# A change to a kernel

A Trainium2 kernel in raw Bass. Each change is traced through the code before it is run; then its result is given, and at the end why.

## The inputs

From the reference program:

~~~python
D_MODEL = 1024
BATCH = 1
SEQ = 512
DEPTH = 2
N_A_LAYERS = DEPTH // 2
N_B_LAYERS = DEPTH - N_A_LAYERS
HEAD_DIM = 64
MIX_WIDTH = D_MODEL
MEM_HEADS = 4
MEM_WIDTH = MEM_HEADS * HEAD_DIM
MAIN_WIDTH = MIX_WIDTH - MEM_WIDTH
CHUNK = 128
A_GROUPS = 6
A_GROUP_DIM = MAIN_WIDTH // A_GROUPS
FOX_HEADS = MAIN_WIDTH // HEAD_DIM
Q_BLOCK = 128
N_MEM = 256
D_FF = -(-8 * D_MODEL // (3 * 256)) * 256
RMS_EPS = 1e-6
LN_EPS = 1e-5
FORGET_BIAS = 4.0
DEPTH_2 = 1
GRID_W = 64
CTX_LEN = 256
RWKV_WIDTH = 512
RWKV_HEAD = 64
RWKV_HEADS = RWKV_WIDTH // RWKV_HEAD
DECAY_LORA = 32
AAA_LORA = 32
GATE_LORA = 96
DIFF_WIDTH = D_MODEL - RWKV_WIDTH
DIFF_HEAD = 64
DIFF_HEADS = DIFF_WIDTH // (2 * DIFF_HEAD)
D_FF_2 = 2816
CONV_W = 3
ROPE_THETA = 10000.0
NORM_EPS = 1e-6
LN_X_EPS = 64e-5
SUBLN_EPS = 1e-5
ATTN_SCALE = DIFF_HEAD ** -0.5
RWKV_COLS = 3 * RWKV_WIDTH + DECAY_LORA + AAA_LORA + GATE_LORA
DIFF_QK = DIFF_HEADS * 2 * DIFF_HEAD
DIFF_V = DIFF_HEADS * 2 * DIFF_HEAD
def setup_inputs(seed=0):
    out = dict(first_inputs(seed))
    for name, value in second_inputs(seed + 1).items():
        if name != "x":
            out[name + "_2"] = value
    return out
def setup_inputs(seed=0):
    import zlib
    import numpy as np
    out = dict(_drawn_inputs(seed))
    spreads = {}
    factors = {'ln_mem': 5.145,
     'ln_v_b': 5.96,
     'b_forget': 28.248,
     'b_mod_2': 3.492,
     'g_pre_mix_2': 6.924,
     'g_post_mix_2': 8.0,
     'g_pre_ffn_2': 5.818,
     'g_post_ffn_2': 8.0,
     'w2_fwd_2': 43.373,
     'a0_fwd_2': 8.0,
     'a2_fwd_2': 5.32,
     'w2_bwd_2': 41.506,
     'a0_bwd_2': 8.0,
     'a2_bwd_2': 5.351,
     'k_a_2': 2.724,
     'r_k_2': 3.559,
     'ln_x_w_2': 200.0,
     'ln_x_b_2': 200.0,
     'lam_q1_2': 8.0,
     'lam_k1_2': 8.0,
     'lam_q2_2': 39.027,
     'lam_k2_2': 8.0,
     'subln_w_2': 200.0,
     'ffn_conv_b_2': 8.0,
     'ln_shared': 5.384,
     'c_ctx_2': 2.803,
     'w0_fwd_2': 6.923,
     'w0_bwd_2': 6.378,
     'k_k_2': 44.321}
    for name, (base, spread) in spreads.items():
        noise = np.random.default_rng([zlib.crc32(name.encode()), seed]).standard_normal(out[name].shape)
        drawn = base * np.exp(spread * noise) if base else spread * noise
        out[name] = jnp.asarray(drawn.astype(out[name].dtype))
    for name, factor in factors.items():
        out[name] = (out[name] * factor).astype(out[name].dtype)
    return out
~~~

## The kernel

This version passes the check below. Parts that the changes do not touch are left out, as marked.

~~~python
from contextlib import ExitStack
import numpy as np
import concourse.bass as bass
from concourse import mybir
F32 = mybir.dt.float32
ALU = mybir.AluOpType
ACT = mybir.ActivationFunctionType
AX_X = mybir.AxisListType.X
P = 128
D = 1024
KD = D // P
S = 512
NM = 256
# ... lines 14 to 16 left out
MAIN = 768
HEAD = 64
# ... lines 19 to 21 left out
NEG = -1e30
# ... lines 23 to 31 left out
O_SML = O_MOD + 256
O_ARENA = O_SML + 256
WORDS = 53100
# ... lines 35 to 50 left out
        self.eng, self.sem, self.count, self.per, self.i, self.k = eng, sem, 0, 0, None, 0
    def link(self, ins):
        ins.then_inc(self.sem, 1)
        if self.i is None:
            self.count += 1
            self.eng.wait_ge(self.sem, self.count)
        else:
            self.k += 1
            self.eng.wait_ge(self.sem, self.i * self.per + (self.count + self.k))
# ... lines 60 to 92 left out
def view(M, off, *dims):
    n = int(np.prod(dims))
    v = M[:, off:off + n]
    if len(dims) == 1:
        return v
    names = "abcde"[:len(dims)]
    return v.rearrange("p (" + " ".join(names) + ") -> p " + " ".join(names),
                       **{c: d for c, d in zip(names[1:], dims[1:])})
# ... lines 101 to 103 left out
A_XTOK = O_ARENA
A_MTOK = O_ARENA + 2 * KD * S
A_CTOK = A_MTOK + 2 * D
A_ROWS = WORDS - 2048 - 12 + 1024
def input_turns(k):
    M = k.M
# ... lines 110 to 113 left out
    M = k.M
    out = []
    for off, dst in ((A_MTOK, O_MEM), (A_CTOK, O_CTX)):
# ... lines 117 to 121 left out
def load_rows(k, eng, which):
    rows = view(k.M, A_ROWS, 4, P)
    eng.wait_ge(k.rows_clear, 1)
    for n, (t, r, cnt, c0, width, src) in enumerate(k.row_sources.values()):
        if n % 2 == which:
            eng.dma_start(rows[r:r + cnt, t, c0:c0 + width], src).then_inc(k.rows_in, 16)
def turn_tensor(k, pe, bank, blocks):
    for j, b in enumerate(blocks):
        mm = pe.transpose(bank[:, j * P:(j + 1) * P], b, k.ident)
    mm.then_inc(k.turned, 1)
def input_phase(k, norm):
    def sync(k, sp):
        M, a = k.M, k.a
# ... lines 135 to 147 stand in the diff
                pe.wait_ge(k.turn_read, n - 3)
            turn_tensor(k, pe, k.bank[n % 4], blocks)
        pre_sum_tensor(k, pe, norm, range(KD))
        spread_tensor(k, pe, norm)
    def vector(k, dve):
        dve.memset(k.eps, RMS_EPS)
        dve.memset(view(k.M, A_ROWS, 512), 0.0).then_inc(k.rows_clear, 1)
        for n, (_, dst) in enumerate(input_turns(k)):
            dve.wait_ge(k.turned, n + 1)
            dve.tensor_copy(dst, k.bank[n % 4][:, :]).then_inc(k.turn_read, 1)
# ... lines 158 to 177 left out
        self.before, k.outs = k.outs, k.outs + KD * len(outs)
# ... lines 179 to 210 left out
    for gain, dst, shift in j.outs:
# ... lines 212 to 221 left out
        mm = pe.matmul(out[r, :], k.means[:, 0:32], sq[:, t * P:(t + 1) * P], start=start, stop=stop)
# ... lines 223 to 225 left out
        mm = pe.matmul(out[:, t * P:(t + 1) * P], k.ident[:, 32 * t:32 * t + 1].broadcast_to([P, P]), root, start=True, stop=True)
# ... lines 227 to 235 left out
TMP_BANK, POST_BANK, PRE_BANK, SUM_BANK = 0, 1, 6, 7
# ... lines 237 to 247 left out
def post_square_scalar(k, act, j, n, src):
    if n >= 3:
        act.wait_ge(j.added, (KD - 3) * j.nth + n - 2)
    dst = j.acc if n == 0 else j.sq[:, (n - 1) % 2, :]
# ... lines 252 to 263 left out
        mm = column_sums(k, pe, j.sums, j.sq[:, (n - 1) % 2, :], False, n == KD - 1)
# ... lines 265 to 267 left out
    act.activation(j.root, j.sums, ACT.Sqrt, bias=k.eps).then_inc(j.rooted, 1)
# ... lines 269 to 274 left out
def update_vector(k, dve, j):
    own = k.bank[TMP_BANK]
# ... lines 277 to 313 left out
        self.before, k.outs = k.outs, k.outs + KD * len(outs)
# ... lines 315 to 330 left out
        mm = column_sums(k, pe, j.sums, j.sq[:, c % SQUARES, :], c == 0, c == KD - 1)
# ... lines 332 to 334 left out
    for gain, dst, shift in j.outs:
# ... lines 336 to 340 left out
    for gain, dst, shift in j.outs:
# ... lines 342 to 346 left out
class Phase:
    soft = False
    first_scalar = None
    def __init__(self, name, sync=None, tensor=None, vector=None, scalar=None, pool=None):
        self.name, self.sync, self.tensor, self.vector, self.scalar, self.pool = name, sync, tensor, vector, scalar, pool
    def steps(self, engine):
        step = {"sync": self.sync, "tensor": self.tensor, "vector": self.vector, "scalar": self.scalar, "pool": self.pool}[engine]
        return step if isinstance(step, list) else [step] if step else []
    def done(self, engine):
        return [step for step in self.steps(engine) if step]
def block_feature(pe, bank, w, c0, m, rhs, kc, k0=0, start=True, stop=True):
    for q in range(kc):
        mm = pe.matmul(bank, w[:, q, c0:c0 + m], rhs(k0 + q), start=start and q == 0, stop=stop and q == kc - 1)
    return mm
def settle(k, pe, phase):
    for other, s in k.phase_end.items():
        if other != "tensor":
            pe.wait_ge(s, k.phase_index[phase] + 1)
# ... lines 365 to 368 left out
    def block(self, k, pe, bank, w, rhs, settled=True):
# ... lines 370 to 377 left out
        mm = pe.matmul(bank, act_chunk(q), w[:, q, :], start=q == 0, stop=q == kc - 1)
    return mm
def build(nc, a, out, stop=None, consts=None):
    k = Kit()
    k.a = a
    with ExitStack() as ctx:
        k.M = ctx.enter_context(nc.sbuf_tensor("sbuf", [P, WORDS], F32))
        k.psum = ctx.enter_context(nc.psum_tensor("psum", [P, 8 * 512], F32))
        k.bank = [k.psum[:, 512 * i:512 * (i + 1)] for i in range(8)]
        names = []
        def sem(name):
            names.append(name)
            return ctx.enter_context(nc.semaphore(name))
        k.sem = sem
        M = k.M
        k.ident = M[:, O_CST:O_CST + P]
        k.means = M[:, O_CST + P:O_CST + 2 * P]
        k.causal = M[:, O_CST + 2 * P:O_CST + 3 * P]
        k.lower = M[:, O_CST + 3 * P:O_CST + 4 * P]
        k.H = view(M, O_H, KD, S)
        k.memT = view(M, O_MEM, KD, NM)
# ... lines 399 to 405 stand in the diff
        k.norm_sems = {s: sem(f"norm_{s}") for s in NORM_SIGNALS}
        k.post_sems = {s: sem(f"post_{s}") for s in POST_SIGNALS}
        k.pre_sems = {s: sem(f"pre_{s}") for s in PRE_SIGNALS}
        k.pres, k.shifts = 0, 0
        k.attention, k.out_read = None, None
# ... lines 411 to 414 left out
        k.phase_end = {e: sem(f"phase_end_{e}") for e in ("tensor", "vector", "scalar", "pool")}
        k.row_sources = {}
        for t, rows in enumerate(ROWS):
            r = 0
            for name, n in rows:
# ... lines 420 to 430 left out
                    k.row_sources["rwkv_al_taps"] = (t, r, n, 64, 32, a["rwkv_conv_2"][0, :, 1568:1600])
                else:
                    src, w = a["rwkv_conv_2"][0, :, 1600:1696], 96
# ... lines 434 to 439 stand in the diff
        k.phase_index = {p.name: n for n, p in enumerate(phases)}
        block = ctx.enter_context(nc.Block())
        def boundary(eng, me, n):
            eng.drain().then_inc(k.phase_end[me], 1)
            for other, s in k.phase_end.items():
# ... lines 445 to 479 left out
A_A = O_ARENA
A_B = A_A + KD * S
A_MIX = A_B + KD * S
A_Y = A_MIX + KD * S
A_HID = A_Y + KD * S
A_SCR = A_HID + KF * S
A_TMP = A_SCR + 6 * S
assert A_TMP + 4 * S <= WORDS
assert A_TMP + 1024 <= A_ROWS and A_ROWS + 512 <= WORDS and A_MTOK == A_MIX
A_MN = A_HID
A_KM = A_MN + KD * NM
A_VM = A_KM + 2 * NM
A_QM = A_VM + 2 * NM
A_V = A_QM + 2 * S
A_K = A_V + 4 * MAIN
assert A_K + 6 * S <= A_SCR
A_Q = A_Y
A_NEGC = A_Y + 6 * S
# ... lines 498 to 505 stand in the diff
    def tensor(k, pe):
        spread_tensor(k, pe, post)
# ... lines 508 to 536 left out
    def pool(k, pool):
        update_pool(k, pool, post)
    return Phase(name, sync=fills.sync if fills else None, tensor=tensor, scalar=scalar, vector=vector, pool=pool)
# ... lines 540 to 548 left out
def mem_projection(k, L):
    t0 = k.plan
    k.plan += 2
    MN, KM, VM = view(k.M, A_MN, KD, NM) if L == 0 else k.memT, view(k.M, A_KM, 2, NM), view(k.M, A_VM, 2, NM)
# ... lines 553 to 556 left out
    def keys(k, pe):
        wk = k.pe_stream.take(KD, 256)
        for b in range(2):
            block_feature(pe, k.bank[2 + b][:, :NM], wk, b * P, P, lambda q: MN[:, q, :], KD).then_inc(k.half_done, 1)
    def values(k, pe):
        wv = k.pe_stream.take(KD, 256)
        for t in range(2):
            block_token(pe, k.bank[4 + t][:, :NM], lambda q: MN[:, q, t * P:(t + 1) * P], wv, KD).then_inc(k.half_done, 1)
    def vector(k, dve):
# ... lines 566 to 572 stand in the diff
    steps[at_step:at_step] = other.done("tensor")
    def each(name, parts):
        return (lambda k, eng: [step(k, eng) for step in parts]) if parts else None
    return Phase(phase.name, sync=each("sync", other.done("sync") + phase.done("sync")), tensor=steps,
# ... lines 577 to 581 left out
def input_projection_a(k, aside, lead):
    t0 = k.plan
    k.plan += 7
    M = k.M
    A, U, V, QM = view(M, A_A, KD, S), view(M, A_B, 6, S), view(M, A_V, 4, MAIN), view(M, A_QM, 2, S)
    T = view(M, A_K, 4, 4, N2)
    turned = [T[:, n] for n in range(4)]
# ... lines 589 to 596 left out
    units = [Unit(2, [A], turned, first, feature(U, 4))]
    units += [Unit(3 + c, [A], turned, first, token(c), True) for c in range(3)] + [Unit(6, [A], turned, first, feature(QM, 0))]
    seven = Seven(k, t0, units, A_SCR, A_SCR + 2048)
    def sync(k, sp):
        load_columns(k, w, 0, 1024)
        sp.dma_start(view(M, A_MTOK, 2, D), k.a["mem"][0].rearrange("(t p) d -> p t d", p=P)).then_inc(k.mem_in, 16)
        sp.dma_start(view(M, A_CTOK, 2, D), k.a["ctx_2"][0].rearrange("(t p) d -> p t d", p=P)).then_inc(k.ctx_in, 16)
# ... lines 604 to 681 left out
def spatial_prepare(k):
    M = k.M
    V, WS, BC = view(M, A_V, 4, MAIN), view(M, A_WS, 12, P), view(M, A_BC, 3, MAIN)
    turned, st = k.sem("ws_turned"), k.sem("v_stats")
# ... lines 686 to 717 left out
def spatial_gate(k):
    M = k.M
    V, WS, BC, U, MIX = (view(M, A_V, 4, MAIN), view(M, A_WS, 12, P), view(M, A_BC, 3, MAIN), view(M, A_B, 6, S),
# ... lines 721 to 731 left out
    def vector(k, dve):
        for g in range(6):
            dve.wait_ge(mixed, g + 1)
            bias = BC[:, 2:3, g * P:(g + 1) * P].broadcast_to([P, 4, P])
# ... lines 736 to 739 left out
            dve.tensor_tensor(MIX[:, g, :], MIX[:, g, :], U[:, g, :], ALU.mult)
    return Phase("spatial_gate", tensor=tensor, vector=vector)
ATTENTION_SIGNALS = ("scored", "maxed", "raised", "ready", "turned", "copied", "halved", "valued", "inverted", "spread",
                     "spread_read", "taken")
def attention_output(k, L, w, post, between=None):
    M = k.M
    if k.attention is None:
        k.attention = {x: k.sem(f"attention_{x}") for x in ATTENTION_SIGNALS}
        k.attention_count = {x: 0 for x in ATTENTION_SIGNALS}
# ... lines 749 to 755 stand in the diff
    u0, c0, f0 = k.attention_count["copied"], k.attention_count["valued"], k.attention_count["halved"]
    for x, n in (("scored", 2 * N), ("maxed", 2 * N), ("raised", 2 * N), ("turned", 2 * N), ("copied", N), ("halved", NF),
                 ("valued", pairs), ("inverted", pairs), ("spread", pairs), ("spread_read", pairs), ("taken", pairs)):
        k.attention_count[x] += n
    by_head = lambda n, h: 2 * (u0 + n) + h + 1
    by_unit = lambda n: u0 + n + 1
    by_pair = lambda c: c0 + c + 1
    t0 = k.plan
    k.plan += 4
    k.out_read = k.out_read or k.sem("out_projection_read")
    read, r0 = k.out_read, KD * (post.nth // 2)
# ... lines 767 to 777 stand in the diff
    def raised_rows(n, h):
        return PR[:, 2 * (n % 2) + h, :keys(n)]
    def turned_keys(n, h):
        return k.bank[4 + h][:, :keys(n)] if n < NF else k.bank[6][:, NM * h:NM * h + NM]
    def weights(c, h, j):
        return PT[:, c % 2, 4 * h + j, :] if c < fox else PTM[:, c - fox, 2 * h + j, :]
    def value(c, h, j):
        head = 2 * (c if c < fox else c - fox) + h
        return (V if c < fox else VM)[:, j, head * HEAD:(head + 1) * HEAD]
# ... lines 787 to 794 stand in the diff
            if n >= 2:
                pe.wait_ge(raised, by_head(n - 2, 1))
        elif n > NF:
            pe.wait_ge(raised, by_head(n - 1, 1))
        elif fox:
            pe.wait_ge(copied, by_unit(n - 1))
            pe.wait_ge(halved, f0 + n)
        for h in range(2):
# ... lines 803 to 821 stand in the diff
            if n % 4 == 0 and c > fox:
                pe.wait_ge(spread_read, by_pair(c - 1))
            elif n > NF:
                pe.wait_ge(copied, by_unit(n - 1))
            elif fox:
                pe.wait_ge(taken, by_pair(c - 1))
        for h in range(2):
            pe.wait_ge(raised, by_head(n, h))
            if 1 <= n < NF:
# ... lines 831 to 834 left out
    def values(pe, c):
        pe.wait_ge(copied, by_unit(4 * c + 3))
        if c < fox:
            pe.wait_ge(halved, f0 + 4 * c + 4)
        if c == fox and fox:
            pe.wait_ge(spread_read, by_pair(c - 1))
        elif c >= 1:
            pe.wait_ge(taken, by_pair(c - 1))
        n = 4 if c < fox else 2
        for j in range(n):
            q0 = j * P if c < fox else 0
            for h in range(2):
                mm = pe.matmul(product_bank(c)[half(h), q0:], value(c, h, j), weights(c, h, j)[:, q0:], start=j == 0, stop=j == n - 1)
        mm.then_inc(valued, 1)
        pe.wait_ge(inverted, by_pair(c))
        if 1 <= c < fox:
            pe.wait_ge(spread_read, by_pair(c - 1))
        for i in range(4):
            for h in range(2):
                mm = pe.matmul(spread_bank(c)[half(h), i * P:(i + 1) * P],
                               scale[:, 2 * (c % 2) + h, i:i + 1].broadcast_to([P, HEAD]), k.ident, start=True, stop=True)
        mm.then_inc(spread, 1)
    def tensor(k, pe):
# ... lines 858 to 898 left out
        values(pe, pairs - 1)
# ... lines 900 to 905 left out
                block(b, q)
        post_sum_tensor(k, pe, post)
    def vector(k, dve):
# ... lines 909 to 917 stand in the diff
            if c >= 2:
                dve.wait_ge(valued, by_pair(c - 2))
            dve.tensor_copy(PT[:, c % 2, 4:4 + i + 1, i * P:(i + 1) * P],
                            turned_keys(n, 1).rearrange("p (j q) -> p j q", q=P)).then_inc(halved, 1)
        def invert(c):
            dve.wait_ge(raised, by_head(4 * c + 3, 1))
            rows = slice(2 * (c % 2), 2 * (c % 2) + 2)
            if c >= 2:
                dve.wait_ge(spread, by_pair(c - 2))
            dve.reciprocal(scale[:, rows, :], total[:, rows, :]).then_inc(inverted, 1)
        def take(c):
            dve.wait_ge(spread_read, by_pair(c))
            dve.wait_ge(valued, by_pair(c))
            dve.tensor_tensor(out(c), product_bank(c), SP[:, c % 2, :], ALU.mult).then_inc(taken, 1)
# ... lines 932 to 947 left out
        for b in range(KD):
            dve.wait_ge(k.half_done, 2 * t0 + b + 1)
            dve.tensor_copy(Y[:, b, :], bank_of(b)).then_inc(read, 1)
            if b >= 1:
                post_add_vector(k, dve, post, b - 1)
    def scalar(k, act):
        def power(n):
            c, i = units[n]
            for h in range(2):
                u = 2 * (n % 2) + h
# ... lines 958 to 964 stand in the diff
            act.wait_ge(turned, by_head(n, 0 if n < NF else 1))
            if c < fox:
                if c >= 2:
                    act.wait_ge(valued, by_pair(c - 2))
                dst, src = PT[:, c % 2, 0:i + 1, i * P:(i + 1) * P], turned_keys(n, 0)
            else:
                if fox:
                    act.wait_ge(valued, by_pair(fox - 2))
                dst, src = PTM[:, c - fox, :, i * P:(i + 1) * P], k.bank[6]
            act.activation(dst, src.rearrange("p (j q) -> p j q", q=P), ACT.Copy).then_inc(copied, 1)
        def read_spread(c):
# ... lines 976 to 978 left out
            act.activation(SP[:, c % 2, :], spread_bank(c), ACT.Copy).then_inc(spread_read, 1)
        load_power_table(k, act)
        for n in range(N):
# ... lines 982 to 985 left out
            if n < NF and i == 1 and c >= 1:
                read_spread(c - 1)
            elif n + 1 == NF:
                copy(n)
                read_spread(c)
            elif n > NF and i == 0:
                read_spread(c - 1)
        copy(N - 1)
        read_spread(pairs - 1)
        load_root_table(k, act)
# ... lines 996 to 1002 stand in the diff
class Seven:
    def __init__(self, k, t0, units, scratch, copies, width=S // 2):
        self.t0, self.units, self.base = t0, units, k.sevens
        k.sevens += len(units)
        self.product, self.sum, self.copied, self.added, self.inputs = (k.seven[x] for x in SEVEN_SIGNALS)
        self.S, self.CP = view(k.M, scratch, 2, 2, 512), view(k.M, copies, 3, width)
        self.width = width
        self.half_done, self.k = k.half_done, k
    def quarters(self, u):
        w = self.k.slot((self.t0 + self.units[u].tile) % SLOTS, KD, 256)
# ... lines 1013 to 1018 left out
    def wait_product(self, eng, u, p):
        if p == 3:
            eng.wait_ge(self.half_done, 2 * (self.t0 + self.units[u].tile + 1))
# ... lines 1022 to 1104 left out
class Unit:
    def __init__(self, tile, x, turned, inputs, out, by_token=False):
        self.tile, self.inputs, self.out, self.by_token = tile, inputs, out, by_token
        self.parts, self.turned = token_quarters(x), turned
    def moving(self, p):
        B11, B12, B21, B22 = self.parts
        T1, T2, T3, T4 = self.turned
        own = {6: T2, 5: T1, 7: T3, 4: T4}
# ... lines 1113 to 1115 left out
def token_quarters(x):
# ... lines 1117 to 1126 left out
    top, low = slice(0, 4), slice(4, 8)
    return part(top, 0, total // 2), part(top, total // 2, total), part(low, 0, total // 2), part(low, total // 2, total)
def input_projection_b(k, lead):
    t0 = k.plan
    k.plan += 11
    M = k.M
    A, B = view(M, A_A, KD, S), view(M, A_B, KD, S)
    Q, K, V, QM, NEGC = view(M, A_Q, 6, S), view(M, A_K, 6, S), view(M, A_V, 4, MAIN), view(M, A_QM, 2, S), view(M, A_NEGC, S)
# ... lines 1135 to 1138 left out
    Z, E, R = NEGC[0:12, :], view(M, A_SCR, S)[0:12, :], view(M, A_SCR + S, S)[0:12, :]
# ... lines 1140 to 1145 left out
    units = [Unit(2, [B], TB, first + 1, feature(K, 4))]
    units += [Unit(3 + c, [B], TB, first + 1, token(c), True) for c in range(3)]
    units += [Unit(7 + c, [A], TA, first + 2, feature(Q, 2 * c)) for c in range(3)] + [Unit(10, [A], TA, first + 2, feature(QM, 0))]
    seven = Seven(k, t0, units, A_MN, A_SP)
    FORGET = 3
    def sync(k, sp):
        load_columns(k, wkv, 0, 1536)
        sp.dma_start(k.bf, k.a["b_forget"].rearrange("(h o) -> h o", o=1)).then_inc(k.bf_in, 16)
# ... lines 1154 to 1160 stand in the diff
                wt = k.pe_stream.take(KD, 256)
            if h == 0:
                lead.block(k, pe, k.bank[0], wt, lambda q: B[:, q, :], settled=False)
# ... lines 1164 to 1176 left out
    def scalar(k, act):
        for h in range(4):
            act.wait_ge(k.half_done, 2 * t0 + h + 1)
            act.activation(K[:, h, :], k.bank[h], ACT.Copy).then_inc(read, 1)
        for u in range(len(units)):
            seven.copy(act, u)
            if u == FORGET + 1:
                act.wait_ge(k.half_done, 2 * (t0 + 7))
                act.activation(Z, k.bank[7][0:12, :], ACT.Copy).then_inc(read, 1)
            if u == FORGET + 2:
                act.wait_ge(logged, 1)
                k.act.link(act.activation(E, E, ACT.Exp, scale=-1.0))
                act.activation(E, E, ACT.Ln, bias=1.0).then_inc(logged, 1)
# ... lines 1190 to 1215 left out
    return Phase("input_projection_b", sync=sync, tensor=tensor, scalar=scalar, vector=vector)
# ... lines 1217 to 1246 left out
def ffn_up(k, name, nth, w1, w2, c1, c2, lead, conv=None, aside=None):
    t0 = k.plan
    k.plan += 2 * UNITS
    M, s, gate = k.M, k.up, 1 if conv else 0
    A, HID = view(M, A_A, KD, S), view(M, A_HID, KF, S)
# ... lines 1252 to 1256 left out
    B = (A[:, 0:4, 0:N2], A[:, 0:4, N2:S], A[:, 4:8, 0:N2], A[:, 4:8, N2:S])
# ... lines 1258 to 1265 left out
    copied = lambda u, t: 2 * (nth * UNITS + u) + t + 1
# ... lines 1267 to 1334 left out
    def conv_scalar(k, act):
        for u in range(UNITS):
# ... lines 1337 to 1339 left out
            for n, b in enumerate((1, 0)):
                for t in range(2):
                    act.wait_ge(s["added"], added(u, ("c21", "c12")[n], t))
                    act.activation(conv_out(u, t, b), CT[:, t, b, :], ACT.Identity, scale=vec(u, b, t, "tap1"),
                                   bias=vec(u, b, t, "bias")).then_inc(s["centred"], 1)
# ... lines 1345 to 1452 left out
def ffn_down(k, name, nth, w, post, up, aside=None):
    t0 = k.plan
    k.plan += 16
    M, s, G = k.M, k.down, KD // 2
    Y = view(M, A_Y, KD, S)
# ... lines 1458 to 1460 left out
    B, TH = hidden_quarters(k)
# ... lines 1462 to 1468 left out
    copied = lambda g: nth * G + g + 1
# ... lines 1470 to 1580 left out
    return Phase(name, sync=sync, tensor=tensor, vector=vector, scalar=scalar)
def first_block_phases(k, stop):
    M = k.M
    k.plan = 0
    k.ws_in, k.bf_in = k.sem("spatial_in"), k.sem("b_forget_in")
    k.bf = M[0:12, O_SML + 200:O_SML + 201]
    k.scrap = M[0:1, O_SML + 202:O_SML + 203]
    A, B, Y, MN = view(M, A_A, KD, S), view(M, A_B, KD, S), view(M, A_Y, KD, S), view(M, A_MN, KD, NM)
# ... lines 1589 to 1591 left out
    for L in range(2):
# ... lines 1593 to 1637 left out
T_ALL = NC_CTX + S
TT = T_ALL // P
LAM_INIT = 0.8 - 0.6 * 1.0
LN_X_EPS = 64e-5
CH = 64
# ... lines 1643 to 1648 left out
D_PT = D_ROPE + P + 2 * S
D_P = D_PT + 2 * TT * S
D_LAM = D_P + 6 * T_ALL
D_SQ = WORDS - 4 * S
# ... lines 1653 to 1689 left out
class Adaptive:
    def __init__(self, k):
        self.done = 0
        self.rows_out, self.turned = k.sem("mod_rows_out"), k.sem("mod_turned")
        self.rows = view(k.M, A_TMP + 3 * S, 256)
# ... lines 1695 to 1697 left out
    def fills(self, k, banks=(5, 2, 3, 4, 5)):
        g, t0, rows = self.done, k.plan, self.rows
# ... lines 1700 to 1702 left out
        turned = [k.bank[b][:, 256:260].rearrange("p (n two) -> p n two", two=2) for b in banks[1:]]
        own = [slice(32 * i, 32 * i + 2) for i in range(4)]
# ... lines 1705 to 1732 left out
        def vector(k, dve):
            dve.wait_ge(self.turned, 4 * g + 4)
            b = O_VEC + VCOL["b_mod_2"] + 8 * g
            bias = k.M[:, b:b + 8].rearrange("p (c o) -> p c o", o=1)
# ... lines 1737 to 1746 left out
        for name, (v, c, which, plus) in (("gx", ("g_pre_mix_2", 8, 0, 1.0)), ("gc", ("g_pre_mix_2", 8, 1, 1.0)),
                                          ("gf", ("g_pre_ffn_2", 32, 0, 1.0)), ("pm", ("g_post_mix_2", 16, 0, 0.0)),
                                          ("pf", ("g_post_ffn_2", 40, 0, 0.0))):
# ... lines 1750 to 1754 left out
def mod_col(k, c, which=0):
# ... lines 1756 to 1760 left out
def diff_projection(k, lead):
    t0 = k.plan
    k.plan += 6
    M = k.M
    A, C = view(M, A_A, KD, S), k.ctxT
    Q, K, V = view(M, D_Q, 4, S), view(M, D_K, 4, T_ALL), view(M, D_V, TT, 512)
# ... lines 1767 to 1770 left out
    L = view(M, D_LAM, 4, HEAD)
# ... lines 1772 to 1777 left out
    turned = [view(M, o, 4, HALF_ALL) for o in (A_B, A_B + 4 * HALF_ALL, D_P + 2 * HEAD, D_P + 2 * HEAD + 4 * HALF_ALL)]
# ... lines 1779 to 1784 left out
    units = [Unit(2 + c, [C, A], turned, first, feature(2 * c)) for c in range(2)]
# ... lines 1786 to 1804 left out
        pe.matmul(k.bank[7], rot, blocks[n], start=True, stop=True).then_inc(rotated, 1)
# ... lines 1806 to 1821 left out
    def vector(k, dve):
# ... lines 1823 to 1831 left out
        for h in range(4):
            dve.wait_ge(k.half_done, 2 * t0 + h + 1)
            dve.tensor_scalar(Q[:, h, :], q_bank(h), HEAD ** -0.5, None, ALU.mult).then_inc(read, 1)
        for u in range(len(units)):
# ... lines 1836 to 1846 left out
            if u == 0:
                for n in range(2):
                    k.dve.link(dve.tensor_tensor(prod[:, n, :], L[:, 2 * n, :], L[:, 2 * n + 1, :], ALU.mult))
                dve.tensor_reduce(lam[:, 0:2], prod, AX_X, ALU.add).then_inc(dots, 1)
# ... lines 1851 to 1853 left out
    def scalar(k, act):
        for u in range(len(units)):
            seven.copy(act, u)
            if u == 1:
                act.wait_ge(dots, 1)
                act.activation(lam[:, 0:2], lam[:, 0:2], ACT.Exp).then_inc(exps, 1)
    return Phase("diff_projection", sync=sync, tensor=tensor, vector=vector, scalar=scalar)
def diff_attention(k):
    M = k.M
    Q, K, V = view(M, D_Q, 4, S), view(M, D_K, 4, T_ALL), view(M, D_V, TT, 512)
    MIX, SQ = view(M, A_MIX, KD, S), view(M, D_SQ, 4, S)
    PT, PR = view(M, D_PT, 2, TT, S), view(M, D_P, 3, 2, T_ALL)
    top, total, ratio, floor = view(M, O_SML, 2, 2), view(M, O_SML + 4, 4, 2, 4), view(M, O_SML + 36, 2), view(M, O_SML + 40, 4, 4)
    units = [(h, i) for h in range(4) for i in range(4)]
# ... lines 1868 to 1874 stand in the diff
    k.diffpost = squared, summed, rooted, inverted = [k.sem(f"diffpost_{x}") for x in ("squared", "summed", "rooted", "inverted")]
    def scores(pe, u, m):
        h, i = units[u]
        if u >= 1:
            pe.wait_ge(raised, m0 + 2 * u - 1 + m)
        r = slice(64 * m, 64 * m + 64)
        pe.matmul(k.bank[2 * m], Q[r, h, i * P:(i + 1) * P], K[r, h, 0:512], start=True, stop=True)
# ... lines 1882 to 1888 stand in the diff
            mm = pe.transpose(k.bank[TURN + j // 4][:, (j % 4) * P:(j % 4 + 1) * P], PR[:, u % 3, 0, j * P:(j + 1) * P], k.ident)
        mm.then_inc(turned, 1)
    def values(pe, h, keys):
        if 0 in keys:
            pe.wait_ge(copied, u0 + 4 * h + 4)
            if h >= 1:
                pe.wait_ge(taken, h0 + h)
        for j in keys:
            mm = pe.matmul(k.bank[VALUE], V[:, j, h * P:(h + 1) * P], PT[:, h % 2, j, :], start=j == 0, stop=j == TT - 1)
        if TT - 1 in keys:
            mm.then_inc(valued, 1)
# ... lines 1900 to 1982 left out
        mm = pe.matmul(out[32 * t:32 * t + 32, :], floor[:, h, t:t + 1].broadcast_to([P, 32]), k.ident, start=False, stop=True)
    mm.then_inc(summed, 1)
def latents(k, pe, what):
    W, A, C = view(k.M, A_MIX, KD, 160), view(k.M, A_A, KD, S), k.ctxT
    raised, m0 = k.attention["raised"], k.attention_count["raised"]
# ... lines 1988 to 1993 left out
    bank, rhs, chunks = {"context": (k.bank[1][:, :NC_CTX], C, range(KD)), "first": (k.bank[0], A, range(0, KD // 2)),
                         "last": (k.bank[0], A, range(KD // 2, KD))}[what]
# ... lines 1996 to 2007 left out
    M = k.M
# ... lines 2009 to 2035 left out
def load_masks(k, sp):
# ... lines 2037 to 2042 left out
    for h in range(2):
        rows = slice(h * CH, (h + 1) * CH)
        own = lambda name, n: const(name, rows, 0, n * P).rearrange("p (n w) -> p n w", n=n)[:, :, rows]
        for name, n in (("x1", 2), ("y1", 2), ("level", 2 * LEVELS)):
            dst = tile(name, rows, 0, n * CH).rearrange("p (n w) -> p n w", n=n)
# ... lines 2048 to 2061 left out
def rwkv_projection(k):
    t0 = k.plan
    k.plan += 6
    M = k.M
    A, C = view(M, A_A, KD, S), k.ctxT
    R, K, V = (view(M, o, 4, T_ALL) for o in (R_R, R_K, R_V))
# ... lines 2068 to 2071 left out
    SQ, N = view(M, R_TMP, 2, T_ALL), view(M, R_TMP + 2 * T_ALL, 2, T_ALL)
# ... lines 2073 to 2085 left out
    def part(n):
# ... lines 2087 to 2089 left out
        dst = {"r": R, "k": K, "v": V}[x][:, f, :]
# ... lines 2091 to 2168 left out
    def scalar(k, act):
        steps = begin(k, "scalar", act)
        for n, (x, f) in enumerate(items):
# ... lines 2172 to 2192 left out
            else:
                dst, taps, m, _ = part(n)
# ... lines 2195 to 2217 left out
    def vector(k, dve):
# ... lines 2219 to 2229 left out
        for n, (x, f) in enumerate(items):
# ... lines 2231 to 2238 left out
            else:
                dst, taps, m, _ = part(n)
# ... lines 2241 to 2267 left out
HEADS = (slice(0, CH), slice(CH, 2 * CH))
def by_head(pe, out, lhsT, rhs, start=True, stop=True):
    for h in HEADS:
        mm = pe.matmul(out[h], lhsT[h], rhs[h], start=start, stop=stop)
    return mm
def crosswise(pe, out, lhsT, rhs, start=True, stop=True):
    for h, o in zip(HEADS, HEADS[::-1]):
        mm = pe.matmul(out[o], lhsT[h], rhs[h], start=start, stop=stop)
    return mm
def rwkv_loop(k):
    M = k.M
# ... lines 2279 to 2282 left out
    B = [[v(RW["B"] + 512 * (2 * n + d), 4, 2, CH) for d in range(2)] for n in range(2)]
    K = [[v(RW["K"] + 512 * (2 * n + d), 4, 2, CH) for d in range(2)] for n in range(2)]
    GB, GK = ([v(RW[x] + 1024 * n, 8, 2, CH) for n in range(2)] for x in ("GB", "GK"))
    XY = [v(RW["X"] + 1024 * n, 2, 8, CH) for n in range(2)]
    Y, X = [x[:, 0] for x in XY], [x[:, 1] for x in XY]
# ... lines 2288 to 2293 left out
    ident = [k.ident[h, h] for h in HEADS]
# ... lines 2295 to 2325 left out
        wait = lambda name, value: pe.wait_ge(sems[name], value)
# ... lines 2327 to 2383 left out
                mm.then_inc(sems["turned"], 1)
# ... lines 2385 to 2504 left out
        wait = lambda name, value: act.wait_ge(sems[name], value)
# ... lines 2506 to 2520 left out
        def tokens_copied(value, dst, bank, scale=1.0):
# ... lines 2522 to 2561 left out
    def vector_steps(k, dve):
        wait = lambda name, value: dve.wait_ge(sems[name], value)
# ... lines 2564 to 2606 left out
        def evacuate(g, tile, d, slot):
            w = P if main(g) else CH
            src_ = k.bank[6 + d].rearrange("p (f t) -> p f t", f=4)[:, :, 0:w]
            dst = tile[g % 2][:, half(d)].rearrange("p f w t -> p f (w t)")[:, :, 0:w]
# ... lines 2611 to 2668 left out
    def pool(k, pool):
        wait = lambda name, value: pool.wait_ge(sems[name], value)
        def loff(g, lv):
            if lv == 0:
                wait("gb", g + 1)
            if g >= 1:
                wait("t_done", halves(g - 1, lv, 1))
            pool.tensor_tensor(split(LOFF[lv]), split(GB[g % 2][:, :, 0, :]), both_level(lv), ALU.mult).then_inc(sems["loff"], 1)
        both_level = lambda lv: mask(k, "level", 2 * lv * CH, 2 * CH).rearrange("p (d w) -> p d w", d=2).unsqueeze(2).broadcast_to(
            [P, 2, 4, CH])
        for n in range(-1, NCH):
            g = n + 1
            if g < NCH:
                loff(g, 0)
                wait("y_init", g + 1)
                pool.tensor_tensor(Y[g % 2], Y[g % 2], mask(k, "eye", 0, CH).unsqueeze(1).broadcast_to([P, 8, CH]), ALU.add).then_inc(
                    sems["eye"], 1)
                loff(g, 1)
                if exps_in(n) is not None:
                    wait("prods", prep(exps_in(n), 0))
                for lv in range(2, LEVELS):
                    loff(g, lv)
# ... lines 2691 to 2697 left out
def mixer_output(k, w, post):
    M = k.M
    t0 = k.plan
    k.plan += 4
    MIX, OUT = view(M, A_MIX, KD, S), view(M, A_Y, KD, S)
# ... lines 2703 to 2708 left out
    read, r0 = k.out_read, KD * (post.nth // 2)
    made, gates, gated, centred, copied, inverted, spread, scaled, mixed = (
        k.sem(f"mixer_{x}") for x in ("made", "gates", "gated", "centred", "copied", "inverted", "spread", "scaled", "mixed"))
# ... lines 2712 to 2724 left out
    def tensor(k, pe):
# ... lines 2726 to 2741 left out
        def spread_root(f):
# ... lines 2743 to 2747 left out
            for t in range(4):
                for h, r in enumerate(HEADS):
                    row = 32 * t + 16 * h
# ... lines 2751 to 2839 left out
def second_block_phases(k, stop, out):
    M = k.M
    k.rope_in, k.rwkv_in = k.sem("rope_in"), k.sem("rwkv_in")
    A, Y = view(M, A_A, KD, S), view(M, A_Y, KD, S)
    ph = []
    ph += [diff_projection(k, k.second_lead), diff_attention(k)]
    k.adaptive.rows = k.memT.rearrange("p a b -> p (a b)")[:, 0:256]
# ... lines 2847 to 2868 left out
    turned, copied, last_copied = k.turned, k.turn_read, k.sem("final_last_copied")
    n0 = 2 * KD + 1
    o = out[0].rearrange("(t p) d -> p t d", p=P)
    bank = lambda c: k.bank[2 + c % 5]
# ... lines 2873 to 2895 left out
    def pool(k, pool):
        update_pool(k, pool, post)
# ... lines 2898 to 2912 left out
def shape_constants():
    p = np.arange(P)
    ident = np.eye(P, dtype=np.float32)
    means = np.full((P, P), 1.0 / D, np.float32)
    causal = np.where(p[None, :] <= p[:, None], 0.0, NEG).astype(np.float32)
# ... lines 2918 to 2934 left out
    head = hd[:, None] == np.arange(2)[None, :]
# ... lines 2936 to 2964 left out
~~~

## The check

Each version is built for the chip and then run in the instruction-level simulator with its race detector on. The run must end, and the outputs must be finite and agree with the reference within bounds. A version can fail by a data race, a semaphore race, a deadlock, NaN or inf, wrong values, a read of memory that it has not written, or a refusal by the build. The simulator fills memory that was never written with NaN and refuses most reads of bytes that still belong to an earlier tile.

## Change 1, to the kernel above

~~~diff
--- before.py
+++ after.py
@@ -135,13 +135,13 @@
         sp.dma_start(M[:, O_CST:O_CST + 512], a["const_base"]).then_inc(k.const_in, 16)
         x = a["x"][0].rearrange("(t p) d -> p t d", p=P)
         for n in range(4):
-            sp.dma_start(view(M, A_XTOK, 4, D)[:, :, 256 * n:256 * n + 256], x[:, :, 256 * n:256 * n + 256]).then_inc(k.x_in[n], 16)
+            sp.dma_start(view(M, A_XTOK, 4, D)[:, :, 256 * n:256 * n + 256], x[:, :, 256 * n:256 * n + 256]).then_inc(k.part_in[n], 16)
         load_rows(k, sp, 0)
     def tensor(k, pe):
         pe.wait_ge(k.const_in, 16)
         for n, (blocks, _) in enumerate(input_turns(k)):
             if n < KD and n % 2 == 0:
-                pe.wait_ge(k.x_in[n // 2], 16)
+                pe.wait_ge(k.part_in[n // 2], 16)
             if n == KD:
                 pe.wait_ge(k.rows_in, 16 * k.n_rows)
             if n >= 4:
@@ -399,7 +399,7 @@
         k.ctxT = view(M, O_CTX, KD, NC_CTX)
         k.slot = lambda n, kc, cols: view(M, O_RING + n * SLOT_WORDS, kc, cols)
         k.const_in, k.mem_in, k.ctx_in, k.rows_in, k.rows_clear = (sem(x) for x in ("const_in", "mem_in", "ctx_in", "rows_in", "rows_clear"))
-        k.x_in = [sem(f"x_in{n}") for n in range(4)]
+        k.part_in = [sem(f"part_in{n}") for n in range(4)]
         k.turned, k.turn_read, k.out_sent, k.half_done = sem("turned"), sem("turn_read"), sem("out_sent"), sem("half_done")
         k.dve_steps, k.act_steps = sem("dve_steps"), sem("act_steps")
         k.norms, k.sums, k.posts, k.outs = 0, 0, 0, 0
@@ -434,6 +434,7 @@
                 k.row_sources[name] = (t, r, n, 0, w, src)
                 r += n
         k.n_rows = len(k.row_sources)
+        k.decays = nc.dram_tensor("forget_decays", (12, S), F32).ap()
         phases = first_block_phases(k, stop)
         if stop is None or stop.endswith("2"):
             phases += second_block_phases(k, stop, out)
@@ -498,8 +499,11 @@
 A_WS = A_Y
 A_BC = A_Y + 2 * 6 * P
 A_PT = A_A
-A_PR = A_TMP
+A_SPREAD = A_TMP + 2 * S
+A_PR = A_TMP + 4 * S
 A_SP = A_K + 6 * S
+FOX_BIAS = P * (1 + 2 + 3 + 4)
+assert 4 * FOX_BIAS <= 2 * S + 6 * S + 2 * S and A_TMP + 8 * S <= WORDS
 assert A_SP + 2 * S <= A_SCR
 def norm_phase(k, name, pre, post, fills=None):
     first, second, last = (fills.steps("tensor") if fills else []) + [None] * (0 if fills else 3)
@@ -566,7 +570,10 @@
         for b in range(4):
             dve.wait_ge(k.half_done, 2 * t0 + b + 1)
             dst = KM[:, b, :] if b < 2 else VM[:, b - 2, :]
-            dve.tensor_copy(dst, k.bank[2 + b][:, :NM])
+            if b < 2 and L == 0:
+                dve.tensor_scalar(dst, k.bank[2 + b][:, :NM], HEAD ** -0.5, None, ALU.mult)
+            else:
+                dve.tensor_copy(dst, k.bank[2 + b][:, :NM])
     return Phase(f"mem_projection{L}", sync=sync, tensor=[keys, values, None], vector=vector)
 def beside(phase, other, at_step):
     steps = phase.done("tensor")
@@ -749,7 +756,6 @@
     scored, maxed, raised, _, turned, copied, halved, valued, inverted, spread, spread_read, taken = (
         k.attention[x] for x in ATTENTION_SIGNALS)
     fox = 6 if L else 0
-    factor = 1.0 if L else HEAD ** -0.5
     pairs = fox + 2
     units = [(c, i) for c in range(pairs) for i in range(4)]
     N, NF = 4 * pairs, 4 * fox
@@ -767,11 +773,16 @@
     w = w.rearrange("(c p) n -> p c n", p=P)
     Q, K, V = view(M, A_Q, 6, S), view(M, A_K, 6, S), view(M, A_V, 4, MAIN)
     QM, KM, VM = view(M, A_QM, 2, S), view(M, A_KM, 2, NM), view(M, A_VM, 2, NM)
-    NEGC, MIX, Y = view(M, A_NEGC, S), view(M, A_MIX, KD, S), view(M, A_Y, KD, S)
-    PT, PTM, PR, SP = view(M, A_PT, 2, 8, S), view(M, A_PT, 2, 4, S), view(M, A_PR, 4, S), view(M, A_SP, 2, S)
+    MIX, Y = view(M, A_MIX, KD, S), view(M, A_Y, KD, S)
+    PT, PTM, PR, SP = view(M, A_PT, 2, 8, S), view(M, A_PT, 2, 4, S), view(M, A_PR, 4, S), view(M, A_SPREAD, 2, S)
     top, total, scale = view(M, O_SML, 4), view(M, O_SML + 4, 4, 4), view(M, O_SML + 20, 4, 4)
     half = lambda h: slice(64 * h, 64 * h + 64)
     keys = lambda n: P * (units[n][1] + 1) if n < NF else NM
+    BIAS = lambda c: view(M, A_B if c == 0 else A_SP + 2 * FOX_BIAS * ((c - 1) % 2), 2, FOX_BIAS)
+    row = lambda i: slice(P * i * (i + 1) // 2, P * (i + 1) * (i + 2) // 2)
+    if fox:
+        bias_in, bias_ready = k.part_in[0:2], k.attention["ready"]
+        k.attention_count["ready"] += fox
     bank_of = lambda b: k.bank[b if b < 6 else b - 6]
     def score(n, h):
         return (k.bank[2 * ((n + 1) % 2) + h] if n < NF else k.bank[4 + h])[:, :keys(n)]
@@ -787,8 +798,31 @@
     product_bank = lambda c: k.bank[6 if c < fox else 7]
     spread_bank = lambda c: k.bank[7 if c < fox else 6]
     out = lambda c: MIX[:, c if c < fox else 6 + c - fox, :]
+    def load_bias(sp, c):
+        if c >= 3:
+            sp.wait_ge(maxed, by_head(4 * (c - 2) + 3, 1))
+        for h in range(2):
+            for i in range(4):
+                n = P * (i + 1)
+                sp.dma_start(BIAS(c)[:, h, row(i)], k.decays[2 * c + h:2 * c + h + 1, 0:n].broadcast_to([P, n])).then_inc(
+                    bias_in[c % 2], 16)
     def sync(k, sp):
+        if fox:
+            load_bias(sp, 0)
+            for s in k.phase_end.values():
+                sp.wait_ge(s, k.phase_index["input_projection_b"] + 1)
+            load_bias(sp, 1)
+            load_bias(sp, 2)
         load_columns(k, w, 0, D)
+        for c in range(3, fox):
+            load_bias(sp, c)
+    def pool(k, pool):
+        for c in range(fox):
+            pool.wait_ge(bias_in[c % 2], 16 + 128 * (c // 2 + 1))
+            for i in range(4):
+                own = BIAS(c)[:, :, row(i).stop - P:row(i).stop]
+                ins = pool.tensor_tensor(own, own, k.causal.unsqueeze(1).broadcast_to([P, 2, P]), ALU.add)
+            ins.then_inc(bias_ready, 1)
     def scores(pe, n):
         c, i = units[n]
         if n < NF:
@@ -803,19 +837,7 @@
             rows = half(h)
             q, key = (Q[rows, c, i * P:(i + 1) * P], K[rows, c, :keys(n)]) if n < NF else \
                 (QM[rows, c - fox, i * P:(i + 1) * P], KM[rows, c - fox, :])
-            mm = pe.matmul(score(n, h), q, key, start=True, stop=n >= NF)
-            if n >= NF:
-                mm.then_inc(scored, 1)
-        if n >= NF:
-            return
-        if n == 0:
-            pe.wait_ge(k.bf_in, 32)
-        for h in range(2):
-            rows = slice(64 * h, 64 * h + 12)
-            head = 64 * h + 2 * c + h
-            pe.matmul(score(n, h), k.ident[rows, head:head + 1].broadcast_to([12, P]), NEGC[rows, :keys(n)], start=False, stop=False)
-        for h in range(2):
-            pe.matmul(score(n, h)[:, i * P:], k.ident, k.causal, start=False, stop=True).then_inc(scored, 1)
+            pe.matmul(score(n, h), q, key, start=True, stop=True).then_inc(scored, 1)
     def turns(pe, n):
         c, i = units[n]
         if n >= NF:
@@ -909,9 +931,14 @@
         def maximum(n):
             for h in range(2):
                 t = top[:, 2 * (n % 2) + h:2 * (n % 2) + h + 1]
+                if n < NF and n % 4 == 0 and h == 0:
+                    dve.wait_ge(bias_ready, units[n][0] + 1)
                 dve.wait_ge(scored, by_head(n, h))
-                k.dve.link(dve.tensor_reduce(t, score(n, h), AX_X, ALU.max))
-                dve.tensor_scalar(t, t, -factor, None, ALU.mult).then_inc(maxed, 1)
+                if n < NF:
+                    dve.tensor_tensor_reduce(score(n, h), score(n, h), BIAS(units[n][0])[:, h, row(units[n][1])], -1.0, 3e38,
+                                             ALU.add, ALU.min, t).then_inc(maxed, 1)
+                else:
+                    dve.tensor_reduce(t, score(n, h), AX_X, ALU.max, negate=True).then_inc(maxed, 1)
         def copy(n):
             c, i = units[n]
             dve.wait_ge(turned, by_head(n, 1))
@@ -958,7 +985,7 @@
                 act.wait_ge(maxed, by_head(n, h))
                 if n >= 2:
                     act.wait_ge(turned, by_head(n - 2, h))
-                act.activation(raised_rows(n, h), score(n, h), ACT.Exp, bias=top[:, u:u + 1], scale=factor,
+                act.activation(raised_rows(n, h), score(n, h), ACT.Exp, bias=top[:, u:u + 1], scale=-1.0 if n < NF else 1.0,
                                accum_out=total[:, 2 * (c % 2) + h, i:i + 1]).then_inc(raised, 1)
         def copy(n):
             c, i = units[n]
@@ -996,7 +1023,7 @@
         for b in range(KD):
             act.wait_ge(read, r0 + b + 1)
             post_square_scalar(k, act, post, b, Y[:, b, :])
-    return Phase(f"attention_output{L}", sync=sync, tensor=tensor, vector=vector, scalar=scalar)
+    return Phase(f"attention_output{L}", sync=sync, tensor=tensor, vector=vector, scalar=scalar, pool=pool if fox else None)
 SEVEN_ORDER = (1, 2, 6, 5, 7, 4, 3)
 SEVEN_BASE = {"c11": "copied", "u2": "copied", "v2": "u2", "u3": "u2", "c22": "u3", "c21": "u3", "c12": "v2"}
 SEVEN_SIGNALS = ("product", "sum", "copied", "added", "inputs")
@@ -1154,7 +1181,8 @@
         load_columns(k, wkv, 1536, 1548)
         load_columns(k, wb, 0, 1024)
         sp.wait_ge(logged, 3)
-        sp.dma_start(NEGC[64:76, :], NEGC[0:12, :]).then_inc(k.bf_in, 16)
+        sp.dma_start(k.decays, NEGC[0:12, :]).then_inc(k.bf_in, 16)
+        sp.wait_ge(k.bf_in, 32)
     def tensor(k, pe):
         for h in range(4):
             if h % 2 == 0:
@@ -1868,7 +1896,7 @@
     N = len(units)
     scored, maxed, raised, ready, turned, copied, valued, taken = (
         k.attention[x] for x in ("scored", "maxed", "raised", "ready", "turned", "copied", "valued", "taken"))
-    m0, t0, u0, h0 = (k.attention_count[x] for x in ("scored", "turned", "copied", "valued"))
+    m0, t0, u0, h0, r0 = (k.attention_count[x] for x in ("scored", "turned", "copied", "valued", "ready"))
     score = lambda m: k.psum[:, 1024 * m:1024 * m + T_ALL]
     TURN, VALUE = 4, 6
     k.latents = k.sem("latents")
@@ -1882,7 +1910,7 @@
         pe.matmul(k.bank[2 * m + 1][:, :256], Q[r, h, i * P:(i + 1) * P], K[r, h, 512:768], start=True,
                   stop=True).then_inc(scored, 1)
     def turns(pe, u):
-        pe.wait_ge(ready, u + 1)
+        pe.wait_ge(ready, r0 + u + 1)
         if u >= 1:
             pe.wait_ge(copied, u0 + u)
         for j in range(TT):
~~~

### Trace

1. The hunks in order.
- Input phase, `build`: `k.x_in` becomes `k.part_in`, four semaphores.
- `build`: new DRAM tensor `k.decays`, (12, 512) fp32.
- Layout: `A_SPREAD = A_TMP + 2 * S`, `A_PR = A_TMP + 4 * S`, `FOX_BIAS` = 128*10 = 1280 words, and an assert.
- `mem_projection`: for L == 0 the keys are scaled by 1/8. `factor` goes.
- `attention_output`: `BIAS` buffers, `load_bias` on SP, a causal add on Pool, semaphore `ready` now used here. The bias and causal matmuls are removed.
- `maximum` uses `tensor_tensor_reduce` into the score bank. `power` uses scale -1 or 1.
- `input_projection_b`: NEGC goes to DRAM, and SP waits for `bf_in` 32.
- `diff_attention`: `ready` gets the offset `r0`.

2. Rename. The input phase adds 16 to each of `part_in[0..3]`. PE waits for 16 at n = 0, 2, 4, 6. Every printed use is renamed. After the phase `part_in[0]` and `part_in[1]` stand at 16, which the constant 16 in the Pool wait counts.

3. Space. From A_HID, `A_V` is 2048+512+512+1024 = 4096, `A_K` is 7168 and `A_SP` is 10240. `KF*S` = 22*512 = 11264, so `A_SCR` = `A_SP` + 1024 exactly. Two BIAS slots of 2560 words end at `A_SP` + 5120 = 1024 + 3072 + 1024 past `A_SP`, which is `A_TMP` + 2S = `A_SPREAD`. SP ends at `A_TMP` + 4S, where PR begins. The regions abut without overlap. BIAS(0) takes 2560 of the 4096 words at A_B. The value of `O_ARENA` is left out, so `A_TMP + 8 * S <= WORDS` cannot be summed; the assert stands on it.

4. Does DRAM hold the decays before they are read? SP waits `logged` 3, writes `k.decays` from `NEGC[0:12, :]`, then waits `bf_in` 32. The b_forget load gives 16 and this store 16, so 32 needs both in full. `load_bias(sp, 0)` follows on the same sequencer. The DMA page requires exactly such a completion wait, so this read is ordered.

5. Can BIAS(0) overwrite B while B is still read? Load 0 is not behind the phase end. It follows `logged` 3. ACT issues its part of the logging at u == 5, after `seven.copy` of units 0 to 5. Units 0 to 3 use B; units 4 to 7 use A. The forget product on bank 7 reads B and ACT waits for it at u == 4. Matmuls complete in program order, so later unit products imply the earlier reads of B. Where TB lies is left out, but its readers are also units 0 to 3. No printed line shows a conflict.

6. Slots for c = 1 to 5: 0, 1, 0, 1, 0. Load 1 and load 2 write over scratch of the previous phase, after SP waits all `phase_end`. Load 3 waits `maxed` by_head(7, 1), the last reader of BIAS(1); load 4 waits for c = 2 and load 5 for c = 3. The buffers themselves are safely reused.

7. Semaphore counts of the loads. One `load_bias` issues 2*4 = 8 DMAs of 16, thus 128. Pool waits:
- c = 0: `part_in[0]` >= 144.
- c = 1: `part_in[1]` >= 144.
- c = 2: `part_in[0]` >= 272.
- c = 3: `part_in[1]` >= 272, and so on up to 400.

The totals match. Can anything other than load 0 fill the 144? Load 2 uses `bias_in[0]` as well. SP runs: load 0, waits on `phase_end`, load 1, load 2. For c = 2 the test `c >= 3` is false, so no `maxed` wait is made. The four `phase_end` increments come from tensor, vector, scalar and pool at the end of `input_projection_b`; none of them has waited for load 0. SP never waits for `bias_in`. Load 0's eight DMAs and load 2's eight DMAs can therefore be in flight together on one semaphore.

8. Does the queue order repair that? The DMA page of the Trainium skill says completion is not FIFO per issuing engine, and that two in-flight DMAs on one semaphore let a lower threshold pass early. Example: seven DMAs of load 0 give 16 + 112 = 128, then 16 increments of load 2 reach 144 while the last row of BIAS(0) is still landing. Pool then adds `k.causal` to bytes a DMA is writing. Here different increments can meet a wait.

9. Do the later pairs share the fault? Load 3 on `part_in[1]` waits `maxed` of c = 1, which follows `bias_ready` 2, which follows Pool's wait of 144 on `part_in[1]`. Load 4 waits `maxed` of c = 2, behind Pool's 272. Load 5 is behind Pool's c = 3 wait. Those are ordered; only loads 0 and 2 are not.

10. Arithmetic. `tensor_tensor_reduce` gives -(score + bias) in the bank and its minimum -max in `t`. `power` forms exp(-1 * bank + t) = exp(s - max). Memory units use a negated max and scale 1. For L == 0 the keys carry 1/8, the old `factor`. Values agree. The instruction has one PSUM and one SBUF tensor input, fp32 out, which is legal; Pool touches only SBUF.

11. Waits around `maximum` and `top`. The removed link covered only the two steps on `t`, now one instruction. `scored(n)` follows `raised(n-2)` for the bank, so `t` is free. DVE writes the bank after `scored`, and ACT reads after `maxed`. The removed `pe.wait_ge(k.bf_in, 32)` served the NEGC read that left with it.

12. `ready`. Pool gives 6, and `attention_count["ready"] += fox` makes r0 = 6. `diff_attention` waits 6 + u + 1, which matches.

13. Progress. SP loads 3 to 5 need `maxed` of c - 2, whose bias is already issued before them. No cycle shows in the printed lines; the body of `load_columns` is left out.

14. Weighing. The certain finding is step 7: the wait of 144 on `part_in[0]` is open to the increments of load 2. A race detector looks at what orders them rather than at the schedule that happened. The overwrite in step 8 is the same fault as data and comes after it. Values would be right on a kind schedule. The forecast is a semaphore race on `part_in[0]`, with doubt left over whether the detector credits same-queue DMAs with order.

Verdict before the run: it fails with a semaphore race (chance of passing: 21 in 100).

### Result

The version failed with a semaphore race.

~~~text
SemaphoreRace: SP (I-243) increments semaphore 105:part_in0 from 144 to 160 and is not ordered after Pool (I-20920)'s wait for it >= 144, which can be met by SP (I-223) (incremented it to 32), SP (I-224) (incremented it to 48), SP (I-225) (incremented it to 64), SP (I-226) (incremented it to 80), SP (I-227) (incremented it to 96), SP (I-228) (incremented it to 112), SP (I-229) (incremented it to 128), SP (I-230) (incremented it to 144) and also by SP (I-224) (incremented it to 48), SP (I-225) (incremented it to 64), SP (I-226) (incremented it to 80), SP (I-227) (incremented it to 96), SP (I-228) (incremented it to 112), SP (I-229) (incremented it to 128), SP (I-230) (incremented it to 144) and this update: on hardware the wait may pass after either.
~~~

## Trying a fix

Step 7 already found this. I-223 to I-230 fit load 0, raising `part_in0` from 16 to 144; I-243 is an increment from load 2, which no wait places behind Pool's wait for 144 (I-20920). The repair makes SP wait for Pool's first `bias_ready` before load 2.

~~~diff
--- before.py
+++ after.py
@@ -813,4 +813,5 @@
                 sp.wait_ge(s, k.phase_index["input_projection_b"] + 1)
             load_bias(sp, 1)
+            sp.wait_ge(bias_ready, 1)
             load_bias(sp, 2)
         load_columns(k, w, 0, D)
~~~

Pool raises `bias_ready` to 1 only after its wait for 144, so every increment of load 2 now follows that wait; the counts stay 144, 272 and 400. No cycle shows: Pool's first turn needs only load 0, issued earlier on SP, though the left-out boundary and `load_columns` bodies leave doubt. Loads 3 to 5 are already ordered through `maxed`. The main risk is a second fault so far hidden, in the moved buffers or the fused reduce. Chance of passing: 77 in 100.

The patched version passed the check.

The pass confirms that ordering load 2 behind Pool's first wait closes the race, and shows no second fault (the patched version was not run on a chip). This cures it. It gives up the overlap of loads 0 and 2, and puts load 2 and `load_columns` behind Pool's whole first causal add, slightly more than needed. An SP wait for `part_in[0]` at 144 before load 2 would also do, since load 2 would then follow every increment that Pool's wait counts (not run).

## Why change 1 failed

The deciding rule, on the Trainium skill's DMA page: completion is not FIFO per issuing engine, and two in-flight DMAs on one semaphore can satisfy a wait early. An increment outside the count must follow the wait or the increments it counts. Before the change the same four semaphores, then named `x_in`, took one DMA each, and `bf_in` was awaited at its full 32. On a chip Pool could add `k.causal` to bytes of BIAS(0) that have not landed (not run).

The trace in hindsight. The forecast was right. Step 7 decided it, and step 8 named the kind of substitution the message prints: an increment of load 2 in place of one of load 0. Step 9's ordering of loads 3 to 5 recounts correctly. Step 3 left `O_ARENA` and step 5 the place of TB to unprinted lines; step 13 did so for `load_columns`. Step 10 took the operand order of `tensor_tensor_reduce` on a guess. The patched version keeps the lines behind these points, apart from one more wait on SP, so its pass settles them for the simulator. The failing run settles step 14's doubt: the detector took no order between the increments of loads 0 and 2 from their issue on SP.

To carry over. When DMA loads rotate over a few completion semaphores, check, for every pair on one semaphore of which a wait counts only the earlier load, that the later load is issued only after a wait proving that the consumer's wait on the earlier one has passed, or that all the increments it counts have arrived; first trips exempted from the reuse wait (here `c >= 3`) need their own check.
